# A change to a kernel

A Trainium2 kernel in raw Bass. Each change is traced through the code before it is run; then its result is given, and at the end why.

## The inputs

From the reference program:

~~~python
D_MODEL = 1024
BATCH = 1
SEQ = 256
DEPTH = 1
CHUNK = 64
Q_BLOCK = 128
HEAD_DIM = 64
N_HEADS_A = 8
N_HEADS_B = 8
N_IDX_HEADS = 8
IDX_DIM = 64
MAX_SELECTED_KEYS = 256
ROT_DIM = HEAD_DIM // 4
ROPE_THETA = 500000.0
N_EXPERTS = 32
TOP_K = 4
D_EXPERT = D_MODEL
SWIGLU_LIMIT = 7.0
SWIGLU_ALPHA = 1.702
EXPERT_BLOCK = 256
RMS_EPS = 1e-6
PROJ_WIDTHS = (N_HEADS_A * HEAD_DIM, HEAD_DIM, HEAD_DIM, N_IDX_HEADS * IDX_DIM, IDX_DIM, N_IDX_HEADS, N_HEADS_B * HEAD_DIM, N_HEADS_B * HEAD_DIM, N_HEADS_B * HEAD_DIM, D_MODEL, D_MODEL)
D_PROJ = sum(PROJ_WIDTHS)
kernel_name = 'hybrid_dsa_stickbreak_moe_block'
_drawn_inputs = setup_inputs
def setup_inputs(seed: int = 0) -> dict:
    key = jax.random.key(seed)
    ks = jax.random.split(key, 16)
    def normal(k, shape, scale):
        return jax.random.normal(k, shape, jnp.float32) * scale
    L = DEPTH
    wa = N_HEADS_A * HEAD_DIM
    wb = N_HEADS_B * HEAD_DIM
    return {
        'x': normal(ks[0], (BATCH, SEQ, D_MODEL), 1.0),
        'norm_mix_g': 1.0 + normal(ks[1], (L, D_MODEL), 0.02),
        'w_in': normal(ks[2], (L, D_MODEL, D_PROJ), D_MODEL ** -0.5),
        'q_norm_g': 1.0 + normal(ks[3], (L, HEAD_DIM), 0.02),
        'k_norm_g': 1.0 + normal(ks[4], (L, HEAD_DIM), 0.02),
        'w_proj_a': normal(ks[5], (L, wa, D_MODEL), wa ** -0.5),
        'w_proj_b': normal(ks[6], (L, wb, D_MODEL), wb ** -0.5),
        'w_out': normal(ks[7], (L, D_MODEL, D_MODEL), D_MODEL ** -0.5),
        'norm_ffn_g': 1.0 + normal(ks[8], (L, D_MODEL), 0.02),
        'w_router': normal(ks[9], (L, D_MODEL, N_EXPERTS), D_MODEL ** -0.5),
        'b_router': normal(ks[10], (L, N_EXPERTS), 0.01),
        'w_gate_up': normal(ks[11], (L, N_EXPERTS, D_MODEL, 2 * D_EXPERT), D_MODEL ** -0.5),
        'b_gate_up': normal(ks[12], (L, N_EXPERTS, 2 * D_EXPERT), 0.01),
        'w_down': normal(ks[13], (L, N_EXPERTS, D_EXPERT, D_MODEL), D_EXPERT ** -0.5),
        'b_down': normal(ks[14], (L, N_EXPERTS, D_MODEL), 0.01),
    }
def setup_inputs(seed=0):
    import zlib
    import numpy as np
    out = dict(_drawn_inputs(seed))
    spreads = {}
    factors = {'q_norm_g': 7.078, 'k_norm_g': 5.212, 'b_gate_up': 8.0, 'b_down': 8.0}
    for name, (base, spread) in spreads.items():
        noise = np.random.default_rng([zlib.crc32(name.encode()), seed]).standard_normal(out[name].shape)
        drawn = base * np.exp(spread * noise) if base else spread * noise
        out[name] = jnp.asarray(drawn.astype(out[name].dtype))
    for name, factor in factors.items():
        out[name] = (out[name] * factor).astype(out[name].dtype)
    return out
~~~

## The kernel

This version passes the check below. Parts that the changes do not touch are left out, as marked.

~~~python
from contextlib import ExitStack
import numpy as np
import concourse.bass as bass
from concourse import mybir
F32 = mybir.dt.float32
BF16 = mybir.dt.bfloat16
I32 = mybir.dt.int32
U32 = mybir.dt.uint32
ALU = mybir.AluOpType
ACT = mybir.ActivationFunctionType
AX_X = mybir.AxisListType.X
P = 128
D = 1024
KC = D // P
SEQ = 256
TB = SEQ // P
# ... lines 17 to 24 left out
NE = 32
TOPK = 4
SLOTS = 64
GU, DN = 4, 2
TURNS = GU + DN
PLACES = 12
HALVED = (10, 11)
BREAK = 16
OB = SEQ // SLOTS - 1
# ... lines 34 to 36 left out
ALPHA = 1.702
# ... lines 38 to 44 left out
C_ID, C_SLOT, C_ADM, C_CAUSAL, C_OFF, C_EYE = 0, 128, 256, 768, 1152, 1156
# ... lines 46 to 49 left out
def shape_constants():
# ... lines 51 to 59 left out
    for b in range(TB):
        t = b * P + p
        key = np.arange(SEQ)[None, :]
        c[:, C_ADM + b * SEQ:C_ADM + (b + 1) * SEQ] = np.where(key < (t // CHUNK + 1) * CHUNK, 0.0, NEG)
# ... lines 64 to 67 left out
    ang = np.arange(SEQ, dtype=np.float32)[:, None] * freq[None, :]
# ... lines 69 to 75 left out
    c[:, C_EYE:C_EYE + NE] = (p % NE == np.arange(NE)[None, :]) & (p < 3 * NE)
    return c
def hybrid_block(nc, x, norm_mix_g, w_in, q_norm_g, k_norm_g, w_proj_a, w_proj_b, w_out,
                 norm_ffn_g, w_router, b_router, w_gate_up, b_gate_up, w_down, b_down, consts, out):
    with ExitStack() as ctx:
        def sb(name, shape, dt=F32):
            return ctx.enter_context(nc.sbuf_tensor(name, shape, dt))
        def sem(name):
            return ctx.enter_context(nc.semaphore(name))
# ... lines 85 to 102 left out
        wide_router = once[:, 832:832 + KC * NE + P - NE]
# ... lines 104 to 111 left out
        OBT = sb("OBT", [P, NP2, SEQ])
        bias3 = sb("bias3", [3 * NE, 2 * FF], BF16)
        BG = norm_pair[:, 0:2048]
        WR = wide_router[:, 0:KC * NE].rearrange("p (k e) -> p k e", k=KC)
# ... lines 116 to 134 left out
        gm = hTf = gflat[:, 0:512]
        u1 = tu = actb = gflat[:, 512:1024]
        act_fours = actb.rearrange("p (j h) -> p h j", h=4)
        sg, ysb = gflat[:, 1024:1536], gflat[:, 1536:2048]
        hT = hTf.rearrange("p (c r s) -> p c r s", c=4, r=2)
        ofl = cst[:, C_ADM:C_OFF]
        GT = ofl[:, 0:256]
        OH = ofl[:, 256:384].rearrange("p (b s) -> p b s", b=TB)
        PG = ofl[:, 384:640].rearrange("p (b s) -> p b s", b=TB)
        RK = ofl[:, 640:704].rearrange("p (e b) -> p e b", b=TB)
        GE = ofl[:, 704:768].rearrange("p (e b) -> p e b", b=TB)
        rkc, gtc = ofl[:, 768:770], ofl[:, 770:772]
# ... lines 147 to 152 stand in the diff
        EX = obf[:, 656:720].rearrange("p (b e) -> p b e", b=TB)
        GPAD = obf[:, 720:976].rearrange("p (b e) -> p b e", b=TB)
        AS = sb("AS", [P, TB, NE], BF16)
        before, every = tab[:, 0, :], tab[:, 1, :]
        CNT = sb("CNT", [P, 1], I32)
        SELE = sb("SELE", [3 * NE, SLOTS], BF16)
        ONEB = sb("ONEB", [3 * NE, SLOTS], BF16)
        ident = cst[:, C_ID:C_ID + P]
# ... lines 161 to 164 left out
        adm = cst[:, C_ADM:C_ADM + TB * SEQ].rearrange("p (b s) -> p b s", b=TB)
# ... lines 166 to 170 left out
        eye3 = cst[0:3 * NE, C_EYE:C_EYE + NE]
        Pp = ctx.enter_context(nc.psum_tensor("Pp", [P, 2, 512], F32))
        Ap = ctx.enter_context(nc.psum_tensor("Ap", [P, 4, 512], F32))
        Bp = ctx.enter_context(nc.psum_tensor("Bp", [P, 2, 512], F32))
        Gps, Ups, Yps, Tps = Pp[:, 0, :], Pp[:, 1, :], Bp[:, 0, :], Bp[:, 1, :]
        Rps = Bp[:, 0, 0:3 * NE].rearrange("p (z e) -> p z e", z=3)
        in_c, in_id, in_v, in_b, in_r = (sem(n) for n in ("in_c", "in_id", "in_v", "in_b", "in_r"))
        y_zero, in_bd = sem("y_zero"), sem("in_bd")
        in_x = [sem(f"in_x{b}") for b in range(TB)]
        unit_in = [sem(f"unit_in{u}") for u in range(14)]
        first_lo, first_hi = sem("first_lo"), sem("first_hi")
        place_full = [sem(f"place_full{i}") for i in range(PLACES)]
        gu_used, dn_used = sem("gu_used"), sem("dn_used")
        in_gp, g_pr = sem("in_gp"), sem("g_pr")
        v_chain = sem("v_chain")
        a_chain = sem("a_chain")
        g_chain = sem("g_chain")
        bias_ok, a_bsp, v_bsp = sem("bias_ok"), sem("a_bsp"), sem("v_bsp")
        in_g, p_half, m_gn, a_gn = sem("in_g"), sem("p_half"), sem("m_gn"), sem("a_gn")
        a_sq, v_ms, p_rt, v_xr = sem("a_sq"), sem("v_ms"), sem("p_rt"), sem("v_xr")
        g_tab, g_wr, v_hs = sem("g_tab"), sem("g_wr"), sem("v_hs")
        m_xt, a_xt, v_xt = sem("m_xt"), sem("a_xt"), sem("v_xt")
        m_half, a_half = sem("m_half"), sem("a_half")
        v_roti, v_rota = sem("v_roti"), sem("v_rota")
        m_ti, v_ti, m_ta, v_ta = sem("m_ti"), sem("v_ti"), sem("m_ta"), sem("v_ta")
        m_sc, a_relu, v_sum = sem("m_sc"), sem("a_relu"), sem("v_sum")
        m_lg, v_lg, a_ex, v_pr = sem("m_lg"), sem("v_lg"), sem("a_ex"), sem("v_pr")
        m_pt, v_pt, m_pv, v_pv = sem("m_pt"), sem("v_pt"), sem("m_pv"), sem("v_pv")
        m_bz, a_bl, v_bs = sem("m_bz"), sem("a_bl"), sem("v_bs")
        m_bc, v_ba, a_bp, m_bv, a_bo = sem("m_bc"), sem("v_ba"), sem("a_bp"), sem("m_bv"), sem("a_bo")
# ... lines 201 to 206 stand in the diff
        d_gm, a_sg, d_act, m_ht, d_ht = sem("d_gm"), sem("a_sg"), sem("d_act"), sem("m_ht"), sem("d_ht")
        d_loc, d_pg = sem("d_loc"), sem("d_pg")
        m_gt, a_gt, m_y, a_y = sem("m_gt"), sem("a_gt"), sem("m_y"), sem("a_y")
        o_full, o_pe, o_dve, o_act, o_loc = (sem(n) for n in ("o_full", "o_pe", "o_dve", "o_act", "o_loc"))
        m_end, v_out, a_out, outs = sem("m_end"), sem("v_out"), sem("a_out"), sem("outs")
# ... lines 212 to 230 left out
        def dn_src(e, s):
            return w_down[0, e, s * 4 * P:(s + 1) * 4 * P, :].rearrange("(p h) n -> p (h n)", h=4)
        def two_slots(i):
            return slot(2 * i, 0, 4096)
# ... lines 235 to 240 stand in the diff
            return sum(by_rows(i) for i in range(e + 1))
        def features(t, k):
            return t[:, (k // 4) * 512:(k // 4 + 1) * 512].rearrange("p (m j h) -> p m h j", m=2, h=2)[:, (k % 4) // 2, k % 2, :]
# ... lines 244 to 250 stand in the diff
        block = ctx.enter_context(nc.Block())
        @block.sync
        def _(sp):
            for b in range(TB):
                sp.dma_start(X[:, b, :], x[0, b * P:(b + 1) * P, :]).then_inc(in_x[b], 16)
            sp.dma_start(ident, consts[:, C_ID:C_ID + P]).then_inc(in_id, 16)
            def load_first_unit():
                dst, src = units[0][0]
                sp.dma_start(dst[:, 0:4, :], src[:, 0:4, :]).then_inc(first_lo, 16)
                sp.dma_start(dst[:, 4:KC, :], src[:, 4:KC, :]).then_inc(first_hi, 16)
            def load_unit(u):
# ... lines 262 to 268 stand in the diff
                if u >= 3:
                    sp.wait_ge(m_half, 4 if u == 3 else 2 if u == 4 else 2 * (u - 1))
                if u:
                    load_unit(u)
# ... lines 273 to 283 left out
                    load_unit(u + 6)
                if u == 4:
                    sp.dma_start(gpair[:, :].rearrange("p (s h) -> p s h", h=2),
                                 norm_ffn_g[0].rearrange("(s p h) -> p s h", p=P, h=2)).then_inc(in_gp, 16)
# ... lines 288 to 294 stand in the diff
                    sp.wait_ge(m_gu, e0 + 1)
                elif i < TURNS - 1:
# ... lines 297 to 307 stand in the diff
                load(turn)
            sp.wait_ge(m_mg, KC)
            load(4)
            load(5)
            load(6)
            sp.wait_ge(y_zero, 1)
            for hf in range(2):
                sp.dma_start(ysb[64 * hf:64 * hf + NE, :], b_down[0, :, hf * 512:(hf + 1) * 512]).then_inc(in_bd, 16)
            load(7)
            sp.wait_ge(bias_ok, 2)
            load_half(10, 0)
            load_half(11, 0)
# ... lines 320 to 323 left out
            load_half(10, 1)
            sp.wait_ge(m_rk, TB)
            load_half(11, 1)
            sp.wait_ge(gu_first, 1)
            load_half(PLACES, 0)
            released(PLACES)
            load_half(PLACES, 1)
            for turn in range(PLACES + 1, TURNS * BREAK + PLACES):
                released(turn)
                load(turn)
            sp.wait_ge(v_rk, 1)
            most = sp.value_load(CNT[0:1, 0:1], min_val=0, max_val=SEQ)
            with sp.If(most > SLOTS):
                for turn in range(TURNS * BREAK, TURNS * BREAK + PLACES):
                    sp.wait_ge(place_full[turn % PLACES], full_count(turn))
                with sp.Fori(0, NE) as e:
                    sp.wait_ge(o_pe, e * (6 * OB) + 1)
                    for d in range(GU):
                        sp.dma_start(places[d], gu_src(e, d)).then_inc(o_full, 16)
                    for s in range(DN):
                        sp.dma_start(places[GU + s], dn_src(e, s)).then_inc(o_full, 16)
# ... lines 345 to 353 stand in the diff
            sp.wait_ge(outs, 64)
        @block.gpsimd
        def _(pool):
            nc.gpsimd.memset(mhalf[:, :], -0.5).then_inc(p_half, 1)
# ... lines 358 to 361 left out
            nc.gpsimd.memset(wide_router[:, KC * NE:], 0.0)
# ... lines 363 to 374 left out
            nc.gpsimd.tensor_tensor(WR[:, :, :], WR[:, :, :], g_neg.unsqueeze(2).to_broadcast([P, KC, NE]), ALU.mult)\
# ... lines 376 to 381 left out
        def _(pe):
            mm, tr = nc.tensor.matmul, nc.tensor.transpose
# ... lines 384 to 392 left out
            def token_half(u, b, n):
                if b == 0:
                    pe.wait_ge(unit_in[u], 16 * len(units[u]))
                bank = half_bank()
                for k in range(KC):
                    last = mm(bank[:, 0:n], XT[:, k, b * P:(b + 1) * P], uview(u, n)[:, k, :],
                              start=k == 0, stop=k == KC - 1)
                close_half(last)
            def column_half(u, hf):
                if hf == 0:
                    pe.wait_ge(unit_in[u], 16)
                bank = half_bank()
                for t in range(2):
                    for k in range(KC):
                        c = (2 * hf + t) * P
                        last = mm(bank[:, t * SEQ:(t + 1) * SEQ], uview(u)[:, k, c:c + P], XT[:, k, :],
# ... lines 409 to 412 left out
            tr(Bp[:, 1, 0:2 * KC], gst[:, :], ident[0:2 * KC, 0:2 * KC]).then_inc(m_gn, 1)
            for b in range(TB):
                pe.wait_ge(v_xr, b + 1)
                for i in range(2):
                    for k in range(4 * i, 4 * i + 4):
                        last = tr(Ap[:, 2 * b + i, (k % 4) * P:(k % 4 + 1) * P], XR[:, b, k * P:(k + 1) * P], ident)
                    last.then_inc(m_xt, 1)
            def first_half(b):
                bank = half_bank()
                for k in range(KC):
# ... lines 423 to 430 left out
                    last = mm(bank, XT[:, k, b * P:(b + 1) * P], uview(0)[:, k, :], start=k == 0, stop=k == KC - 1)
# ... lines 432 to 437 left out
            def query_key_transposes(q0, kbank):
                for b in range(TB):
                    for j in range(NP2):
                        tr(Ap[:, q0 + j // 2, (j % 2) * SEQ + b * P:(j % 2) * SEQ + (b + 1) * P],
                           TM[:, b, (QI if q0 == 0 else QA) + j * P:][:, 0:P], ident)
                    last = tr(kbank[:, b * P:(b + 1) * P], KD[:, b, 0:P] if q0 == 0 else KD[:, b, P:2 * P], ident)
                return last
            pe.wait_ge(v_roti, 1)
            query_key_transposes(0, Ap[:, 2, :]).then_inc(m_ti, 1)
            def head_products(qT, kT, b, base, nk):
                for j in range(NP2):
                    for r in range(2):
                        h = slice(64 * r, 64 * r + 64)
                        if nk == SEQ:
                            dst = Ap[:, 2 * r + j // 2, (j % 2) * SEQ:(j % 2 + 1) * SEQ]
                        else:
                            dst = Ap[:, base + r, j * P:(j + 1) * P]
                        last = mm(dst, qT[h, j, b * P:(b + 1) * P], kT[h, 0:nk], start=True, stop=True)
                return last
            def b_logits(p):
                if p >= 1:
                    pe.wait_ge(a_bo, p)
                for r in range(2):
                    h = slice(64 * r, 64 * r + 64)
                    mm(Bp[:, r, 0:SEQ], KBT[h, p, 0:P], QBT[h, p, :], start=True, stop=False, skip_group_check=True)
                for r in range(2):
                    h = slice(64 * r, 64 * r + 64)
                    last = mm(Bp[:, r, SEQ:384], KBT[h, p, P:SEQ], QBT[h, p, P:SEQ], start=False, stop=False,
                              skip_group_check=True)
                last.then_inc(m_bz, 1)
            def b_sums(p):
                pe.wait_ge(v_bs, p + 1)
                for r in range(2):
                    mm(Bp[:, r, 0:384], lneg, SPt[:, r, :], start=False, stop=False, skip_group_check=True)
                    last = mm(Bp[:, r, P:SEQ], oneg, SPt[:, r, SEQ:384], start=False, stop=True,
                              skip_group_check=True)
                last.then_inc(m_bc, 1)
            def b_values(p):
                pe.wait_ge(a_bp, p + 1)
                for r in range(2):
                    c = slice((2 * p + r) * HD, (2 * p + r + 1) * HD)
                    mm(Bp[64 * r:64 * r + 64, 0, 0:SEQ], VBt[:, 0, c], ET[:, r, 0:SEQ], start=True, stop=False,
# ... lines 480 to 506 left out
            head_products(QIT, KIT, 1, 0, SEQ).then_inc(m_sc, 1)
# ... lines 508 to 519 left out
            head_products(QAT, KAT, 1, 0, SEQ).then_inc(m_lg, 1)
# ... lines 521 to 548 left out
            for c in range(KC):
# ... lines 550 to 553 left out
                for ab, (u, o) in enumerate(((10, OAT), (11, OBT))):
                    pe.wait_ge(unit_in[u], 16)
                    for j in range(NP2):
                        last = mm(Pp[:, c % 2, ab * SEQ:(ab + 1) * SEQ], urows(u)[:, j, c * P:(c + 1) * P],
                                  o[:, j, :], start=j == 0, stop=j == NP2 - 1)
                last.then_inc(m_mg, 1)
            def out_projection(b, hf, c0=0, c1=KC):
                for c in range(c0, c1):
                    if b == 0 and hf == 0:
# ... lines 563 to 565 left out
                    last = mm(Ap[:, 2 * b + hf, :], XT[:, c, b * P:(b + 1) * P],
                              urows(12 + c // 4)[:, c % 4, hf * 512:(hf + 1) * 512], start=c == 0, stop=c == KC - 1)
                if c1 == KC:
                    last.then_inc(m_wo, 1)
            def turn_h(b, i):
                pe.wait_ge(v_hs, 2 * b + i + 1)
                bank = Bp[:, i, :] if b == 0 else Ap[:, i, :]
                for k in range(4 * i, 4 * i + 4):
                    last = tr(bank[:, (k % 4) * P:(k % 4 + 1) * P], X[:, b, k * P:(k + 1) * P], ident)
                last.then_inc(m_xt, 1)
            def router_products(b, i):
                pe.wait_ge(a_xt, 9 + 2 * b + i)
                for k in range(4 * i, 4 * i + 4):
                    last = mm(Pp[:, 0, b * P:(b + 1) * P], XT[:, k, b * P:(b + 1) * P],
                              wide_router[:, k * NE:k * NE + P],
# ... lines 581 to 596 left out
            mm(Rps[:, 0, :], before, AS[:, 0, :], start=True, stop=True, skip_group_check=True).then_inc(m_rk, 1)
            router_products(1, 0)
            turn_h(1, 1)
            def gather_first(b, r):
                for k in range(4 * r, 4 * r + 4):
                    last = mm(first_tokens(r)[:, k % 4, :], features(X[:, b, :], k), OH[:, b, :],
                              start=b == 0 and k == 0, stop=b == 1, skip_group_check=True)
                return last
            def biases():
                for q in range(4):
                    mm((Gps, Ups)[q // 2][64 * (q % 2):64 * (q % 2) + 64, :], SELE[:, :],
# ... lines 608 to 611 left out
            mm(Rps[:, 1, :], every, AS[:, 0, :], start=False, stop=False, skip_group_check=True)
            mm(Rps[:, 2, :], every, AS[:, 0, :], start=False, stop=False, skip_group_check=True)
            gather_first(0, 1)
            pe.wait_ge(v_as, 2)
            mm(Rps[:, 1, :], before, AS[:, 1, :], start=False, stop=True, skip_group_check=True)
            mm(Rps[:, 2, :], every, AS[:, 1, :], start=False, stop=True, skip_group_check=True).then_inc(m_rk, 1)
# ... lines 618 to 622 left out
            gather_first(1, 1).then_inc(m_ga, 1)
            def turn_first_gates():
                pe.wait_ge(v_gp, 1)
                for b in range(TB):
                    last = tr(Yps[:, b * P:(b + 1) * P], GPAD[:, b, :], ident)
                last.then_inc(m_g, 1)
            def gather(out_bank):
                for k in range(KC):
                    for b in range(TB):
                        last = mm(out_bank[:, at_slots(k):at_slots(k) + SLOTS], features(X[:, b, :], k), OH[:, b, :],
                                  start=b == 0, stop=b == 1)
                return last
            def gather_rows(out_bank):
                for b in range(TB):
                    for r in range(2):
                        last = mm(out_bank[64 * r:64 * r + 64, :], OH[:, b, :], X[:, b, r * 512:(r + 1) * 512],
                                  start=b == 0, stop=b == 1, skip_group_check=True)
                return last
            def turn_rows(e):
                pe.wait_ge(a_xg, row_gathers(e))
                for c in range(4):
                    last = tr(Tps[:, c * P:(c + 1) * P], features(xg, c), ident)
                last.then_inc(m_tx, 1)
            def gate_up(w, k):
                for q in range(4):
# ... lines 648 to 671 stand in the diff
                pe.wait_ge(place_full[turn % PLACES], full_count(turn))
                return places[turn % PLACES]
            def gather_expert(e):
                pe.wait_ge(d_oh, e + 2)
                if by_rows(e):
                    gather_rows(Tps).then_inc(m_ga, 1)
                else:
                    gather(Tps).then_inc(m_ga, 1)
            def add_h():
                for b in range(TB):
                    for hf in range(2):
                        mm(Ap[:, 2 * b + hf, :], ident, X[:, b, hf * 512:(hf + 1) * 512], start=False, stop=False,
                           skip_group_check=True)
            def scatter_expert(e):
                pe.wait_ge(a_y, e + 1)
                pe.wait_ge(a_gt, e + 1)
                for b in range(TB):
                    scatter(b)
            def overflow():
                with pe.Fori(0, NE) as e:
                    with pe.Fori(0, OB) as j:
                        n = e * OB + j
                        pe.wait_ge(o_dve, n * 5 + 1)
                        gather(Tps).then_inc(o_pe, 1)
                        pe.wait_ge(o_dve, n * 5 + 2)
                        pe.wait_ge(o_full, e * (TURNS * 16) + TURNS * 16)
                        biases()
                        for k in range(KC):
                            last = gate_up(places[k // 2][:, (k % 2) * 2048:(k % 2 + 1) * 2048], k)
                        last.then_inc(o_pe, 1)
                        pe.wait_ge(o_dve, n * 5 + 4)
                        turn_act().then_inc(o_pe, 1)
                        pe.wait_ge(o_dve, n * 5 + 5)
                        for s in range(DN):
                            last = down(places[GU + s], s)
                        last.then_inc(o_pe, 1)
                        turn_gates().then_inc(o_pe, 1)
                        pe.wait_ge(o_act, n * 3 + 3)
                        for b in range(TB):
# ... lines 711 to 717 stand in the diff
                    biases()
                else:
                    pe.wait_ge(d_x0, 1)
                for k in range(KC):
# ... lines 722 to 728 stand in the diff
                    if k == KC - 1:
# ... lines 730 to 735 stand in the diff
                    gather_expert(e + 1)
                if e == 0:
                    pe.wait_ge(a_g, 1)
                    pe.wait_ge(in_bd, 32)
                    for b in range(TB):
                        scatter(b, start=True)
                elif e != BREAK:
                    scatter_expert(e - 1)
                pe.wait_ge(d_act, e + 1)
                turn_act().then_inc(m_ht, 1)
                if e + 1 < NE and by_rows(e + 1):
                    turn_rows(e + 1)
                if e == NE - 6:
                    add_h()
                pe.wait_ge(d_pg, e + 1)
# ... lines 751 to 757 stand in the diff
            scatter_expert(BREAK - 1)
            pe.wait_ge(v_rk, 1)
            most = pe.value_load(CNT[0:1, 0:1], min_val=0, max_val=SEQ)
            with pe.If(most > SLOTS):
# ... lines 762 to 773 stand in the diff
            chain = [0]
            def link(ins):
                chain[0] += 1
                ins.then_inc(v_chain, 1)
# ... lines 778 to 817 left out
            for b in range(TB):
                dve.wait_ge(m_xt, 2 * b + 2)
                V.tensor_tensor(XT[:, 4:KC, b * P:(b + 1) * P], Ap[:, 2 * b + 1, :].rearrange("p (k t) -> p k t", k=4),
# ... lines 821 to 839 left out
            V.tensor_copy(QIT, Ap[:, 0:2, :].rearrange("p a (j t) -> p (a j) t", j=2))
            V.tensor_copy(KIT, Ap[:, 2, 0:SEQ]).then_inc(v_ti, 1)
# ... lines 842 to 881 left out
            def mask_logits(b, nk, src, count):
                dve.wait_ge(m_lg, count)
                L = W1[:, 0:NH * nk].rearrange("p (h s) -> p h s", h=NH)
                link(V.tensor_tensor(L, src, MB[:, b:b + 1, 0:nk].to_broadcast([P, NH, nk]), ALU.add))
# ... lines 886 to 906 left out
            def out_of_bank(sem_, count, dst, src, done):
                dve.wait_ge(sem_, count)
                V.tensor_copy(dst, src).then_inc(done, 1)
            index_scores(1, SEQ, 1)
            dve.wait_ge(m_ta, 1)
            V.tensor_copy(QAT[:, :, :], Ap[:, 2:4, :].rearrange("p a (j t) -> p (a j) t", j=2))
            V.tensor_copy(KAT[:, :], Bp[:, 0, 0:SEQ]).then_inc(v_ta, 1)
            select_keys(1, SEQ)
            index_scores(0, P, 2)
            b_softplus(0)
            mask_logits(1, SEQ, Ap[:, :, :].rearrange("p a (j s) -> p (a j) s", j=2), 1)
# ... lines 918 to 920 left out
            normalise(SEQ, 1)
            b_argument(1)
            out_of_bank(m_pt, 1, W2, Ap[:, :, :].rearrange("p a n -> p (a n)"), v_pt)
            b_softplus(2)
            b_argument(2)
            out_of_bank(m_pv, 1, OAT[:, :, P:SEQ], Ap[:, 0, :].rearrange("p (j q) -> p j q", j=NP2), v_pv)
            mask_logits(0, P, Ap[:, 2:4, :].rearrange("p a (j s) -> p (a j) s", j=NP2), 2)
# ... lines 928 to 930 left out
            out_of_bank(m_pt, 2, W2[:, 0:1024], Ap[:, 0:2, :].rearrange("p a n -> p (a n)"), v_pt)
            out_of_bank(m_pv, 2, OAT[:, :, 0:P], Ap[:, 2, :].rearrange("p (j q) -> p j q", j=NP2), v_pv)
# ... lines 933 to 942 left out
            V.memset(ysb, 0.0).then_inc(y_zero, 1)
            def add_residual(b, hf):
                dve.wait_ge(m_wo, 2 * b + hf + 1)
                h = X[:, b, hf * 512:(hf + 1) * 512]
                V.tensor_tensor(h, h, Ap[:, 2 * b + hf, :], ALU.add).then_inc(v_hs, 1)
                dve.wait_ge(v_hs, 2 * b + hf + 1)
            def sum_squares(b, hf):
                h = X[:, b, hf * 512:(hf + 1) * 512]
                link(V.tensor_tensor_reduce(gm, h, h, 1.0, 0.0, ALU.mult, ALU.add, sm[:, 2 * b + hf:2 * b + hf + 1]))
# ... lines 952 to 956 left out
            def route(b):
                dve.wait_ge(m_lr, b + 1)
                link(V.scalar_tensor_tensor(out=LGT[:, b, :], in0=Pp[:, 0, b * P:b * P + NE], scalar=nrm[:, b:b + 1],
# ... lines 960 to 972 left out
            def gates(b):
# ... lines 974 to 977 left out
                V.tensor_scalar(GPAD[:, b, 0:NE], EX[:, b, :], sm[:, 6 + b:7 + b], None, ALU.mult)
                V.tensor_scalar(GPAD[:, b, 64:64 + NE], EX[:, b, :], sm[:, 6 + b:7 + b], None, ALU.mult)
# ... lines 980 to 1011 left out
            def take_tokens():
                for r in range(2):
                    last = V.tensor_tensor(xT[:, :, r, :], Tps.rearrange("p (c r s) -> p c r s", c=4, r=2)[:, :, r, :],
                                           gpair[:, 4 * r:4 * r + 4].unsqueeze(2).to_broadcast([P, 4, SLOTS]), ALU.mult)
                return last
            def select_expert(e):
                dve.wait_ge(m_ga, e)
                select_slots(RK[:, e, :]).then_inc(d_oh, 1)
            def spread_expert(e):
                if e:
                    dve.wait_ge(m_gt, e)
                spread_gates(RK[:, e, :], GE[:, e, :]).then_inc(d_pg, 1)
            def take_first():
                for r, (taken, done) in enumerate(((m_g0, d_x0), (m_ga, d_xt))):
# ... lines 1026 to 1029 left out
            def take_expert(e):
                if by_rows(e):
                    dve.wait_ge(m_tx, row_gathers(e))
                else:
                    dve.wait_ge(m_ga, e + 1)
# ... lines 1035 to 1041 stand in the diff
                dve.wait_ge(d_loc, e * 2 + 1)
                V.scalar_tensor_tensor(out=tu, in0=u1, scalar=1.0, in1=gm, op0=ALU.add, op1=ALU.mult)\
                    .then_inc(d_loc, 1)
                dve.wait_ge(d_loc, e * 2 + 2)
                dve.wait_ge(a_sg, e + 1)
                V.tensor_tensor(actb, tu, sg, ALU.mult).then_inc(d_act, 1)
            def turned_expert(e):
                dve.wait_ge(m_ht, e + 1)
                V.tensor_copy(hTf, Yps).then_inc(d_ht, 1)
            def overflow():
                dve.wait_ge(m_gt, BREAK)
                with dve.Fori(0, NE) as e:
                    with dve.Fori(0, OB) as j:
# ... lines 1055 to 1066 left out
                        V.tensor_scalar(gm, Gps, LIMIT, None, ALU.min).then_inc(o_dve, 1)
                        V.tensor_scalar(u1, Ups, LIMIT, -LIMIT, ALU.min, ALU.max).then_inc(o_loc, 1)
                        dve.wait_ge(o_loc, n * 3 + 2)
                        V.scalar_tensor_tensor(out=tu, in0=u1, scalar=1.0, in1=gm, op0=ALU.add, op1=ALU.mult)\
# ... lines 1071 to 1073 left out
                        V.tensor_tensor(actb, tu, sg, ALU.mult).then_inc(o_dve, 1)
                        dve.wait_ge(o_pe, n * 6 + 4)
                        V.tensor_copy(hTf, Yps).then_inc(o_dve, 1)
            def expert(e):
                spread_expert(e)
                if e + 1 < NE and e + 1 != BREAK:
                    select_expert(e + 1)
                swiglu_expert(e)
                turned_expert(e)
                if e + 1 < NE and e + 1 != BREAK:
                    take_expert(e + 1)
            dve.wait_ge(g_pr, 1)
            take_first()
            for b in range(TB):
                last = gates(b)
            last.then_inc(v_gp, 1)
            dve.wait_ge(v_gp, 1)
            for e in range(BREAK):
                expert(e)
            dve.wait_ge(v_rk, 1)
            most = dve.value_load(CNT[0:1, 0:1], min_val=0, max_val=SEQ)
            with dve.If(most > SLOTS):
# ... lines 1096 to 1103 stand in the diff
        @block.scalar
        def _(act):
            A = nc.scalar.activation
            nh = [0]
            def evacuate(*parts):
                act.wait_ge(m_half, nh[0] + 1)
                bank = Pp[:, nh[0] % 2, :]
                for i, (dst, a, n, scale) in enumerate(parts):
                    src = bank[:, a:a + n]
                    if len(dst.shape) == 3:
                        src = src.rearrange("p (j t) -> p j t", t=dst.shape[2])
                    ins = A(dst, src, ACT.Copy, scale=scale)
# ... lines 1116 to 1120 left out
            A(XR[:, 1, :], X[:, 1, :], ACT.Square, accum_out=sm[:, 1:2]).then_inc(a_sq, 1)
            act.wait_ge(m_gn, 1)
            A(gains[:, :], Bp[:, 1, 0:2 * KC], ACT.Copy, scale=-0.5).then_inc(a_gn, 1)
            act.wait_ge(a_gn, 1)
            for b in range(TB):
                act.wait_ge(m_xt, 2 * b + 1)
                for k in range(4):
                    A(XT[:, k, b * P:(b + 1) * P], Ap[:, 2 * b, k * P:(k + 1) * P], ACT.Copy,
                      scale=g_mix[:, k:k + 1]).then_inc(a_xt, 1)
# ... lines 1130 to 1134 left out
            A(bias3[:, :], BG[0:3 * NE, :], ACT.Copy).then_inc(a_bsp, 1)
# ... lines 1136 to 1138 left out
            A(bias3[64:96, :], BG[64:96, :], ACT.Copy).then_inc(a_bsp, 1)
            evacuate((TM[:, 0, QA:QA + 512], 0, 512, 1.0))
            A(bias3[32:64, :], BG[32:64, :], ACT.Copy).then_inc(a_bsp, 1)
# ... lines 1142 to 1144 left out
            A(bias3[64:96, :], BG[64:96, :], ACT.Copy).then_inc(bias_ok, 1)
            def relu(b, n, count):
                act.wait_ge(m_sc, count)
                A(W1[:, 0:n], Ap[:, 0:n // 512, :].rearrange("p a n -> p (a n)"), ACT.Relu).then_inc(a_relu, 1)
            def b_log(p):
                act.wait_ge(m_bz, p + 1)
                A(ET, Bp[:, :, 0:384], ACT.Abs).then_inc(a_chain, 1)
                act.wait_ge(a_chain, 2 * p + 1)
                A(ET, ET, ACT.Exp, scale=-1.0).then_inc(a_chain, 1)
                act.wait_ge(a_chain, 2 * p + 2)
                A(ET, ET, ACT.Ln, bias=1.0).then_inc(a_bl, 1)
            def b_exp(p):
                act.wait_ge(v_ba, p + 1)
                A(ET, NT, ACT.Exp).then_inc(a_bp, 1)
            def b_out(p):
                act.wait_ge(m_bv, p + 1)
                A(OBT[:, p, :], Bp[:, 0, 0:SEQ], ACT.Copy).then_inc(a_bo, 1)
            def a_exp(nk, count):
                act.wait_ge(v_lg, count)
                for h in range(NH):
                    A(W1[:, h * nk:(h + 1) * nk], W1[:, h * nk:(h + 1) * nk], ACT.Exp, bias=sm[:, 8 + h:9 + h],
                      accum_out=sm[:, 80 + h:81 + h]).then_inc(a_ex, 1)
            def gate_half(u, hf):
                ab, c = (u - 6) // 2, 4 * ((u - 6) % 2) + 2 * hf
# ... lines 1169 to 1183 left out
            a_exp(SEQ, 1)
# ... lines 1185 to 1201 left out
            for i in range(4):
                gi = G[:, 2 * i:2 * i + 2, :, :].rearrange("p c r t -> p (c r t)")
                A(gi, gi, ACT.Sigmoid).then_inc(a_sig, 1)
            for b in range(TB):
                for i in range(2):
                    act.wait_ge(m_xt, 5 + 2 * b + i)
                    bank = Bp[:, i, :] if b == 0 else Ap[:, i, :]
                    A(XT[:, 4 * i:4 * i + 4, b * P:(b + 1) * P], bank.rearrange("p (k t) -> p k t", k=4), ACT.Copy)\
                        .then_inc(a_xt, 1)
            for b in range(TB):
                act.wait_ge(v_tk, b + 1)
                A(EX[:, b, :], EX[:, b, :], ACT.Exp).then_inc(a_ge, 1)
            act.wait_ge(m_g, 1)
            A(GT, Bp[:, 0, 0:SEQ], ACT.Copy).then_inc(a_g, 1)
            def expert(e):
                act.wait_ge(d_gm, e + 1)
                A(sg, gm, ACT.Sigmoid, scale=ALPHA).then_inc(a_sg, 1)
                if e + 1 < NE and by_rows(e + 1):
                    act.wait_ge(m_ga, e + 2)
                    A(xg, Tps, ACT.Copy).then_inc(a_xg, 1)
                act.wait_ge(m_gt, e + 1)
                A(GT, Gps[:, 0:SEQ], ACT.Copy).then_inc(a_gt, 1)
                act.wait_ge(m_y, e + 1)
                A(ysb, Yps, ACT.Copy).then_inc(a_y, 1)
            def overflow():
                with act.Fori(0, NE) as e:
                    with act.Fori(0, OB) as j:
                        n = e * OB + j
                        act.wait_ge(o_dve, n * 5 + 3)
                        A(sg, gm, ACT.Sigmoid, scale=ALPHA).then_inc(o_act, 1)
                        act.wait_ge(o_pe, n * 6 + 5)
                        A(ysb, Yps, ACT.Copy).then_inc(o_act, 1)
                        act.wait_ge(o_pe, n * 6 + 6)
                        A(GT, Gps[:, 0:SEQ], ACT.Copy).then_inc(o_act, 1)
            for e in range(BREAK):
                expert(e)
            act.wait_ge(v_rk, 1)
# ... lines 1239 to 1246 stand in the diff
                act.wait_ge(a_out, b + 1)
                act.dma_start(out[0, b * P:(b + 1) * P, 512:D], X[:, b, 512:D]).then_inc(outs, 16)
_INS = ["x", "norm_mix_g", "w_in", "q_norm_g", "k_norm_g", "w_proj_a", "w_proj_b", "w_out", "norm_ffn_g",
        "w_router", "b_router", "w_gate_up", "b_gate_up", "w_down", "b_down"]
def kernel(**inputs):
# ... lines 1252 to 1259 left out
    args.append(nc.dram_tensor("out_h", (1, SEQ, D), F32, kind="ExternalOutput").ap())
# ... lines 1261 to 1263 left out
~~~

## The check

Each version is built for the chip and then run in the instruction-level simulator with its race detector on. The run must end, and the outputs must be finite and agree with the reference within bounds. A version can fail by a data race, a semaphore race, a deadlock, NaN or inf, wrong values, a read of memory that it has not written, or a refusal by the build. The simulator fills memory that was never written with NaN and refuses most reads of bytes that still belong to an earlier tile.

## Change 1, to the kernel above

~~~diff
--- before.py
+++ after.py
@@ -147,6 +147,8 @@
         obf = OBT[:, :, :].rearrange("p j t -> p (j t)")
         xTf, xg = obf[:, 0:512], obf[:, 512:1024]
         xT = xTf.rearrange("p (c r s) -> p c r s", c=4, r=2)
+        gm_last, GT_last = xg, sg[:, 0:SEQ]
+        hT_last = gm_last.rearrange("p (c r s) -> p c r s", c=4, r=2)
         LGT = obf[:, 512:576].rearrange("p (b e) -> p b e", b=TB)
         M8 = obf[:, 576:592].rearrange("p (b k) -> p b k", b=TB)
         MRK = obf[:, 592:656].rearrange("p (b e) -> p b e", b=TB)
@@ -201,6 +203,7 @@
         a_sig, m_mg, v_mg, m_wo = sem("a_sig"), sem("m_mg"), sem("v_mg"), sem("m_wo")
         m_lr, v_tk, a_ge, v_as, m_rk, v_rk = (sem(n) for n in ("m_lr", "v_tk", "a_ge", "v_as", "m_rk", "v_rk"))
         m_g, a_g, v_gp = sem("m_g"), sem("a_g"), sem("v_gp")
+        last_half = sem("last_half")
         m_g0, d_x0, gu_first = sem("m_g0"), sem("d_x0"), sem("gu_first")
         d_oh, m_ga, d_xt, m_gu = sem("d_oh"), sem("m_ga"), sem("d_xt"), sem("m_gu")
         a_xg, m_tx = sem("a_xg"), sem("m_tx")
@@ -235,6 +238,11 @@
         places = [more[:, :, :].rearrange("p a n -> p (a n)"), two_slots(4), two_slots(5), two_slots(3),
                   att_pair[:, 0:4096], unit[:, 1, :], two_slots(0), unit[:, 0, :], two_slots(1), two_slots(2),
                   norm_pair[:, :], gate_rest[:, 2048:6144]]
+        use = [(e, i) for e in range(NE - 2) for i in range(TURNS)]
+        use += [(e, i) for e in (NE - 2, NE - 1) for i in range(GU)]
+        use += [(e, i) for e in (NE - 2, NE - 1) for i in range(GU, TURNS)]
+        turn_of = {piece: turn for turn, piece in enumerate(use)}
+        LAST = TURNS * NE - 1
         def by_rows(e):
             return e != 0 and e != BREAK
         def row_gathers(e):
@@ -244,7 +252,7 @@
         def first_tokens(r):
             return (Tps[:, 0:256], Yps[:, 256:512])[r].rearrange("p (c s) -> p c s", c=4)
         def full_count(turn):
-            halves = turn % PLACES in HALVED or (turn % PLACES == 0 and turn >= PLACES)
+            halves = (turn % PLACES in HALVED) + (turn % PLACES == 0 and turn >= PLACES)
             return 16 * (turn // PLACES + 1 + halves)
         def at_slots(k):
             return ((k % 4) * 2 + k // 4) * SLOTS
@@ -262,7 +270,7 @@
                 for dst, src in units[u]:
                     sp.dma_start(dst, src).then_inc(unit_in[u], 16)
             def load(turn, full=None):
-                e, i = divmod(turn, TURNS)
+                e, i = use[turn]
                 src = gu_src(e, i) if i < GU else dn_src(e, i - GU)
                 sp.dma_start(places[turn % PLACES], src).then_inc(full or place_full[turn % PLACES], 16)
             for u in range(11):
@@ -288,7 +296,7 @@
                 if u == 9:
                     load(0)
             def released(turn):
-                e0, i = divmod(turn - PLACES, TURNS)
+                e0, i = use[turn - PLACES]
                 if i < GU - 1:
                     sp.wait_ge(gu_used, e0 * (GU - 1) + i + 1)
                 elif i == GU - 1:
@@ -297,11 +305,12 @@
                     sp.wait_ge(dn_used, e0 * (DN - 1) + i - GU + 1)
                 else:
                     sp.wait_ge(m_y, e0 + 1)
-            def load_half(turn, h):
-                e, i = divmod(turn, TURNS)
+            def load_half(turn, h, full=None):
+                e, i = use[turn]
                 src = gu_src(e, i) if i < GU else dn_src(e, i - GU)
                 part = slice(2048 * h, 2048 * h + 2048)
-                sp.dma_start(places[turn % PLACES][:, part], src[:, part]).then_inc(place_full[turn % PLACES], 16)
+                sp.dma_start(places[turn % PLACES][:, part], src[:, part])\
+                    .then_inc(full or place_full[turn % PLACES], 16)
             sp.wait_ge(v_pv, 2)
             sp.wait_ge(a_bo, NP2)
             for turn in range(1, 4):
@@ -345,9 +354,12 @@
                 sp.wait_ge(o_pe, NE * 6 * OB + 1)
                 for turn in range(TURNS * BREAK, TURNS * BREAK + PLACES):
                     load(turn, full=o_full)
-            for turn in range(TURNS * BREAK + PLACES, TURNS * NE):
+            for turn in range(TURNS * BREAK + PLACES, LAST):
                 released(turn)
                 load(turn)
+            released(LAST)
+            load_half(LAST, 0, last_half)
+            load_half(LAST, 1)
             for b in range(TB):
                 sp.wait_ge(v_out, b + 1)
                 sp.dma_start(out[0, b * P:(b + 1) * P, 0:512], X[:, b, 0:512]).then_inc(outs, 16)
@@ -648,24 +660,24 @@
                     last = mm((Gps, Ups)[q // 2][64 * (q % 2):64 * (q % 2) + 64, :], xT[:, k % 4, k // 4, :],
                               w[:, q * 512:(q + 1) * 512], start=False, stop=k == KC - 1, skip_group_check=True)
                 return last
-            def turn_act():
+            def turn_act(bank=Yps):
                 for c in range(4):
-                    last = tr(Yps[:, c * P:(c + 1) * P], act_fours[:, c, :], ident)
+                    last = tr(bank[:, c * P:(c + 1) * P], act_fours[:, c, :], ident)
                 return last
-            def down(w, s):
-                for c in range(4):
+            def down(w, s, bank=Yps, turned=hT, c0=0, c1=4):
+                for c in range(c0, c1):
                     for hf in range(2):
-                        last = mm(Yps[64 * hf:64 * hf + 64, :], hT[:, c, s, :],
+                        last = mm(bank[64 * hf:64 * hf + 64, :], turned[:, c, s, :],
                                   w[:, c * 1024 + hf * 512:][:, 0:512], start=s == 0 and c == 0,
                                   stop=s == DN - 1 and c == 3, skip_group_check=True)
                 return last
             def turn_gates():
                 tr(Gps[:, 0:P], PG[:, 0, :], ident)
                 return tr(Gps[:, P:SEQ], PG[:, 1, :], ident)
-            def scatter(b, start=False, stop=False):
+            def scatter(b, start=False, stop=False, gates=GT):
                 for hf in range(2):
                     h = slice(64 * hf, 64 * hf + 64)
-                    last = mm(Ap[:, 2 * b + hf, :], GT[h, b * P:(b + 1) * P], ysb[h, :],
+                    last = mm(Ap[:, 2 * b + hf, :], gates[h, b * P:(b + 1) * P], ysb[h, :],
                               start=start, stop=stop, skip_group_check=True)
                 return last
             def piece(turn):
@@ -711,7 +723,7 @@
                             last = scatter(b)
                         last.then_inc(o_pe, 1)
                 pe.wait_ge(o_full, 16 * (NE * TURNS + PLACES))
-            def expert(e):
+            def gate_up_expert(e):
                 if e:
                     pe.wait_ge(d_xt, e + 1)
                     pe.wait_ge(a_gt, e)
@@ -722,7 +734,7 @@
                     if e == 0 and k == 4:
                         pe.wait_ge(d_xt, 1)
                     if k % 2 == 0:
-                        w = piece(TURNS * e + k // 2)
+                        w = piece(turn_of[e, k // 2])
                     last = gate_up(w[:, (k % 2) * 2048:(k % 2 + 1) * 2048], k)
                     if e == 0 and k == 0:
                         last.then_inc(gu_first, 1)
@@ -730,6 +742,8 @@
                         last.then_inc(m_gu, 1)
                     elif k % 2:
                         last.then_inc(gu_used, 1)
+            def expert(e):
+                gate_up_expert(e)
                 if e == 0:
                     turn_first_gates()
                 if e + 1 < NE and e + 1 != BREAK:
@@ -751,7 +765,7 @@
                 turn_gates().then_inc(m_gt, 1)
                 pe.wait_ge(d_ht, e + 1)
                 for s in range(DN):
-                    last = down(piece(TURNS * e + GU + s), s)
+                    last = down(piece(turn_of[e, GU + s]), s)
                     last.then_inc(m_y if s == DN - 1 else dn_used, 1)
             for e in range(BREAK):
                 expert(e)
@@ -762,12 +776,39 @@
                 pe.sem_inc(o_pe, 1)
                 overflow()
             gather_expert(BREAK)
-            for e in range(BREAK, NE):
+            def last_experts():
+                e, n = NE - 2, NE - 1
+                gate_up_expert(e)
+                gather_expert(n)
+                scatter_expert(e - 1)
+                pe.wait_ge(d_gm, e + 1)
+                pe.wait_ge(d_pg, e + 1)
+                turn_gates().then_inc(m_gt, 1)
+                turn_rows(n)
+                pe.wait_ge(d_act, e + 1)
+                turn_act().then_inc(m_ht, 1)
+                gate_up_expert(n)
+                pe.wait_ge(d_ht, e + 1)
+                down(piece(turn_of[e, GU]), 0).then_inc(dn_used, 1)
+                pe.wait_ge(d_gm, n + 1)
+                pe.wait_ge(d_pg, n + 1)
+                turn_gates().then_inc(m_gt, 1)
+                pe.wait_ge(d_act, n + 1)
+                turn_act(Tps).then_inc(m_ht, 1)
+                down(piece(turn_of[e, GU + 1]), 1).then_inc(m_y, 1)
+                pe.wait_ge(d_ht, n + 1)
+                down(piece(turn_of[n, GU]), 0, Ups, hT_last).then_inc(dn_used, 1)
+                scatter_expert(e)
+                pe.wait_ge(last_half, 16)
+                down(places[LAST % PLACES], 1, Ups, hT_last, 0, 2)
+                down(piece(LAST), 1, Ups, hT_last, 2, 4).then_inc(m_y, 1)
+                pe.wait_ge(a_y, NE)
+                pe.wait_ge(a_gt, NE)
+                for b in range(TB):
+                    scatter(b, stop=True, gates=GT_last).then_inc(m_end, 1)
+            for e in range(BREAK, NE - 2):
                 expert(e)
-            pe.wait_ge(a_y, NE)
-            pe.wait_ge(a_gt, NE)
-            for b in range(TB):
-                scatter(b, stop=True).then_inc(m_end, 1)
+            last_experts()
         @block.vector
         def _(dve):
             V = nc.vector
@@ -1035,7 +1076,7 @@
                 if e:
                     V.tensor_scalar(SELE[:, :], ONEB[:, :], eye3[:, e:e + 1], None, ALU.mult)
                 take_tokens().then_inc(d_xt, 1)
-            def swiglu_expert(e):
+            def swiglu_expert(e, gm=gm):
                 dve.wait_ge(m_gu, e + 1)
                 V.tensor_scalar(gm, Gps, LIMIT, None, ALU.min).then_inc(d_gm, 1)
                 V.tensor_scalar(u1, Ups, LIMIT, -LIMIT, ALU.min, ALU.max).then_inc(d_loc, 1)
@@ -1096,8 +1137,17 @@
                 overflow()
             select_expert(BREAK)
             take_expert(BREAK)
-            for e in range(BREAK, NE):
+            for e in range(BREAK, NE - 2):
                 expert(e)
+            spread_expert(NE - 2)
+            select_expert(NE - 1)
+            swiglu_expert(NE - 2)
+            take_expert(NE - 1)
+            turned_expert(NE - 2)
+            spread_expert(NE - 1)
+            swiglu_expert(NE - 1, gm_last)
+            dve.wait_ge(m_ht, NE)
+            V.tensor_copy(gm_last, Tps).then_inc(d_ht, 1)
             for b in range(TB):
                 dve.wait_ge(m_end, b + 1)
                 V.tensor_copy(X[:, b, 0:512], Ap[:, 2 * b, :]).then_inc(v_out, 1)
@@ -1239,8 +1289,26 @@
             most = act.value_load(CNT[0:1, 0:1], min_val=0, max_val=SEQ)
             with act.If(most > SLOTS):
                 overflow()
-            for e in range(BREAK, NE):
+            def last_experts():
+                e, n = NE - 2, NE - 1
+                act.wait_ge(d_gm, e + 1)
+                A(sg, gm, ACT.Sigmoid, scale=ALPHA).then_inc(a_sg, 1)
+                act.wait_ge(m_ga, n + 1)
+                A(xg, Tps, ACT.Copy).then_inc(a_xg, 1)
+                act.wait_ge(m_gt, e + 1)
+                A(GT, Gps[:, 0:SEQ], ACT.Copy).then_inc(a_gt, 1)
+                act.wait_ge(d_gm, n + 1)
+                A(sg, gm_last, ACT.Sigmoid, scale=ALPHA).then_inc(a_sg, 1)
+                act.wait_ge(m_gt, n + 1)
+                act.wait_ge(d_act, n + 1)
+                A(GT_last, Gps[:, 0:SEQ], ACT.Copy).then_inc(a_gt, 1)
+                act.wait_ge(m_y, e + 1)
+                A(ysb, Yps, ACT.Copy).then_inc(a_y, 1)
+                act.wait_ge(m_y, n + 1)
+                A(ysb, Ups, ACT.Copy).then_inc(a_y, 1)
+            for e in range(BREAK, NE - 2):
                 expert(e)
+            last_experts()
             for b in range(TB):
                 act.wait_ge(m_end, b + 1)
                 A(X[:, b, 512:D], Ap[:, 2 * b + 1, :], ACT.Copy).then_inc(a_out, 1)
~~~

### Trace

1. Hunks in order.
- Names: `gm_last` = `xg` = `obf[:, 512:1024]`; `GT_last` = `sg[:, 0:256]`; `hT_last` is a view of `gm_last`.
- New semaphore `last_half`.
- `use`, `turn_of` and `LAST` = 191 give a new load order.
- `full_count` sums two tests instead of or-ing them.
- `load`, `released` and `load_half` index `use`; `load_half` takes a semaphore.
- The SP tail loads turn 191 as two halves.
- `turn_act`, `down` and `scatter` gain bank, operand and range arguments.
- `gate_up_expert` is split out of `expert`.
- PE, DVE and ACT each get a special sequence for experts 30 and 31. It uses Ups and Tps as extra banks.

2. Load order. Experts 0 to 29 give turns 0..179 in the old order. Turns 180-183 are (30, 0..3), 184-187 are (31, 0..3), 188-189 are (30, 4..5), and 190-191 are (31, 4..5). That totals 192, so `LAST` = 6*32-1 is the last index. The overflow branch touches turns 96..107, where `use` equals the old divmod. PE consumes gate_up 30 (180-183), gate_up 31 (184-187), down 30 s0 (188), down 30 s1 (189), down 31 s0 (190), then 191. This is exactly load order.

3. Does `released` ever name an expert whose release comes too late? Turn 180 releases `use[168]` = (28, 0): `gu_used` ≥ 28*3+1 = 85. Turn 184 releases (28, 4): `dn_used` ≥ 29. Turn 191 releases `use[179]` = (29, 5): `m_y` ≥ 30. Every released piece belongs to expert 28 or 29, both run by the ordinary `expert`. That function still increments `gu_used` three times (k = 1, 3, 5), `dn_used` once and `m_y` once. SP therefore never waits on the new sequence before its last load.

4. Semaphore counts of place 11 (191 % 12 = 11). Turn 11 arrives as two halves, 32. Turns 23..179 are 14 turns, 224. Turn 191 gives 16 on `place_full[11]` from half 1, while half 0 goes to `last_half`. The total is 272. `full_count(191)` = 16*(15+1+1) = 272. For place 0 and turn 12: 16*(1+1+1) = 48 = 16+32. Indices 10, 11 and 0 never satisfy both tests, so the sum equals the old boolean.

5. Does the first part of the last down read only half 0? `down(..., 0, 2)` reads columns c*1024+hf*512 for c = 0, 1, which is 0..2047, the slice of `load_half(LAST, 0)`. It waits `last_half` ≥ 16, the full increment of one DMA; the Trainium skill's DMA page says only the full 16 means the data landed. c = 2, 3 follow `piece(LAST)`. `start` is true only at s = 0, c = 0, so neither s = 1 part clears the sum; `stop` comes at c = 3.

6. PE front of the tail. `gate_up_expert(30)` waits `d_xt` ≥ 31 and `a_gt` ≥ 30. `gather_expert(31)` writes Tps; its old reader `take_tokens` for expert 30 is behind `d_xt` 31. It waits `d_oh` ≥ 33, supplied by `select_expert(31)`. That select waits `m_ga` ≥ 31, given in PE `expert(29)`. `scatter_expert(29)` waits `a_y` and `a_gt` ≥ 30.

7. `turn_gates` for 30 now precedes the `d_act` wait. Might it overwrite Gps while DVE reads it? `pe.wait_ge(d_gm, e + 1)` = 31 closes that: the gm instruction is the only DVE reader of Gps. The following u1 instruction reads Ups, another bank. PG is guarded by `d_pg` ≥ 31.

8. `turn_rows(31)` waits `a_xg` ≥ `row_gathers(31)` = 30 (experts 1..31 without 16). ACT signals it after `m_ga` ≥ 32. Its overwrite of xg follows `turn_rows(30)`, earlier on PE. DVE `take_expert(31)` waits `m_tx` ≥ 30 and overwrites xT and SELE after `m_gu` ≥ 31 was met in swiglu 30. No reader is left.

9. `turn_act` for 30 writes Yps: the last reader, ysb of 29, is behind `a_y` ≥ 30. `gate_up_expert(31)` reuses Gps and Ups: `a_gt` ≥ 31 covers ACT's GT read, and `d_xt` ≥ 32 stands after swiglu 30 on DVE, whose own `d_loc` wait covers the Ups read.

10. Buffers of swiglu 31. `gm_last` overwrites xg after `m_gu` ≥ 32; `turn_rows(31)` precedes that on PE, so both ACT's write and PE's reads are done. Why not gm? hT of 30 lives there and `down(..., 1)` for 30 is still to come; nothing in swiglu 31 writes gm. u1/tu/actb share columns 512:1024, read by `turn_act` of 30; `turned_expert(30)` waited `m_ht` ≥ 31 first. sg is rewritten by ACT after `d_gm` ≥ 32, later than `d_act` 31. The router views that share obf 512:1024 (LGT, M8, MRK, EX, GPAD) have no printed reader this late.

11. Does `GT_last` destroy sg too early? ACT waits `m_gt` ≥ 32 and `d_act` ≥ 32, and the latter is the completion of the only read of sg. GT of 30 remains intact for `scatter_expert(30)`, even if `a_gt` is already 32. PE's second `turn_gates` waits `d_gm` ≥ 32 and `d_pg` ≥ 32; `spread_expert(31)` waits `m_gt` ≥ 31 before changing PG.

12. Back of the tail. `turn_act(Tps)` follows `d_xt` ≥ 32, Tps's last read, and `d_act` ≥ 32. DVE waits `m_ht` ≥ 32 and overwrites gm_last; ACT's sigmoid read finished by `a_sg` ≥ 32, on which actb depended. `down(..., Ups, hT_last)` waits `d_ht` ≥ 32; DVE's Ups read ended before `d_act` 32. Yps takes no write after `m_y` 31, so ACT's ysb copy shares no bank with PE, which is in Ups and Ap by then. Gps is read by ACT only.

13. ysb: ACT writes 30's rows after `m_y` ≥ 31 and 31's rows after `m_y` ≥ 32. The second increment is behind `scatter_expert(30)` on PE, and the Trainium skill's TensorE page says matmuls complete in program order. The last scatter waits `a_y` and `a_gt` = 32.

14. Could the three queues lock? PE's `d_act` 31 needs `a_sg` 31, which needs `d_gm` 31. `d_xt` 32 needs `m_tx`, already issued. `d_gm` 32 needs `turned_expert(30)` (`m_ht` 31, issued) and `m_gu` 32, issued. ACT's GT_last needs `m_gt` 32, issued before PE waits `d_act` 32, and ACT issued sigmoid 31 earlier. ACT reaches the ysb copy before PE needs `a_y` 31. There is no cycle.

15. Legality. Operands are F32 with shapes equal to the old ones: 512 = 4*2*64 and 256 gate columns. GpSimd and DMA touch no PSUM. `gm=gm` binds at definition. The bodies of `biases` and of the slot helpers are partly left out, but are unchanged and called in the same roles. One semaphore more leaves the printed list below the 256 on the core, of which some are reserved.

16. Weighing: no fault was found. The riskiest access is the overwrite of sg by `GT_last`, closed by `act.wait_ge(d_act, n + 1)`; next is the split last load, closed by `last_half` and the count of 272. The forecast is that the version passes.

Verdict before the run: it passes the check (chance of passing: 90 in 100).

### Result

The version passed the check. It also gave the right result on a Trainium2 chip.

## Why change 1 passed

A near version failed with a data race:

~~~text
PsumBankConflict: PSUM bank conflict (core 0): PE WRITE(Pp) and the earlier DVE READ(Pp) both use PSUM bank 0, partitions 0-31, and nothing orders them: the earlier instruction is DVE instruction #586 and engine PE is only synchronized with DVE instructions through #585.
Prior Instruction I-5253 : DVE TensorScalarPtr wait:S[m_gu]>=32 out=[dt.float32@OBT_set+512:[[1024, 128], [1, 512]]] in=[dt.float32@Pp_set:[[1024, 128], [1, 512]], 7] op0=AluOpType.min reverse0=False op1=AluOpType.bypass reverse1=False apply_transpose=False is_tensor_scalar_addr=False is_scalar_tensor_tensor=False is_tensor_tensor_scan=False negate_second_output=False  update:S[d_gm]++1
[cut]
~~~

From that version to this one (the hunks that bear on the fault; 5 others are left out):

~~~diff
--- before.py
+++ after.py
@@ -789,4 +791,5 @@
                 pe.wait_ge(d_ht, e + 1)
                 down(piece(turn_of[e, GU]), 0).then_inc(dn_used, 1)
+                pe.wait_ge(d_gm, n + 1)
                 pe.wait_ge(d_pg, n + 1)
                 turn_gates().then_inc(m_gt, 1)
~~~

The passing version's result is a pass. The weak place is the second `turn_gates().then_inc(m_gt, 1)` in PE `last_experts`. It writes Gps (`Pp[:, 0, :]`, bank 0) early, while `swiglu_expert(NE - 1, gm_last)` may still be reading that bank. Two older waits do not cover this. `spread_expert(NE - 1)` stands before the swiglu on DVE, so `d_pg` = 32 says nothing about the later read. `d_act` ≥ 32 is waited for only after `turn_gates`. The line `pe.wait_ge(d_gm, n + 1)` holds PE until the DVE minimum out of Gps has completed. The next DVE instruction reads Ups, another bank.

The near version lacks that line. The message names its DVE read, I-5253: `wait:S[m_gu]>=32`, input `Pp_set`, output `OBT_set+512` (`gm_last`), update `d_gm`. PE was ordered only through DVE #585, likely the `d_pg` instruction, and the read is #586. The PE writer's instruction is cut from the message; it is likely the first transpose of `turn_gates`. In the ordinary `expert`, PE waits for `d_act` before `turn_gates`, which covers the read.

The rule comes from the message and from the Trainium skill's PSUM page: two engines must be ordered on one bank × quadrant. The near version on a chip: not run.

The trace in hindsight. The forecast was right. Step 11 lists the deciding wait: "PE's second `turn_gates` waits `d_gm` ≥ 32 and `d_pg` ≥ 32". It does not say what the first protects; the reason stands only in step 7, for expert 30. Step 16 ranks the sg overwrite as riskiest, while the near run broke on Gps. Recounted: 16*(15+1+1) = 272 = 32+224+16, and `row_gathers(31)` = 30. Step 15 rested in part on left-out bodies (`biases`, slot helpers). The check and the chip run found no fault in the three-queue order of step 14.

To carry over. When a PSUM write is moved ahead of the wait that used to cover it, check that a remaining wait counts, directly or through another engine's wait, an increment made by the last read of that bank or by a later compute or drain instruction of the reader (a trailing `sem_inc` alone is no completion signal); an increment issued earlier on the reader's queue, like `d_pg` here, does not cover it.
